# A change to a kernel

A Trainium2 kernel in Tile. Each change is traced through the code before it is run; then its result is given, and at the end why.

## The inputs

From the reference program:

~~~python
D_MODEL = 1024
BATCH = 1
SEQ = 1024
DEPTH = 1
MEM_LEN = 256
N_MIXERS = 4
GROUP_WIDTH = D_MODEL // N_MIXERS
DIL_HEADS = 4
DIL_HEAD_DIM = GROUP_WIDTH // DIL_HEADS
DIL_BRANCHES = ((128, 1), (512, 4), (2048, 16))
ATTN_BLOCK = 128
RET_HEADS = 4
RET_DK = GROUP_WIDTH // RET_HEADS
RET_DV = GROUP_WIDTH // RET_HEADS
RET_CHUNK = 128
GLA_HEADS = 4
GLA_DV = GROUP_WIDTH // GLA_HEADS
GLA_DK = GLA_DV // 2
GLA_GATE_RANK = 16
GLA_TAU = 16.0
GLA_CHUNK = 64
S5_CH = 16
S5_GROUPS = GROUP_WIDTH // S5_CH
S5_STATE = 64
S5_DT_MIN = 1e-3
S5_DT_MAX = 1e-1
MEM_HEADS = 4
MEM_HEAD_DIM = D_MODEL // MEM_HEADS
D_FF = (8 * D_MODEL + 767) // 768 * 256
DEEPNORM_ALPHA = (2 * DEPTH) ** 0.25
DEEPNORM_BETA = (8 * DEPTH) ** -0.25
LN_EPS = 1e-5
NEG_INF = -1e30
D_IN = sum(IN_SIZES)
kernel_name = 'hybrid_dilated_ret_gla_s5_block'
_first_inputs = setup_inputs
_narrow_inputs = setup_inputs
~~~

The reference program's inputs, by name, type and shape:

~~~text
x: float32 [1, 1024, 1024]
mem: float32 [1, 256, 1024]
w_in: float32 [1, 1024, 2832]
ret_gn_g: float32 [1, 256]
gla_w_gate: float32 [1, 16, 128]
gla_b_gate: float32 [1, 128]
gla_gn_g: float32 [1, 256]
s5_a_re: float32 [1, 16, 64]
s5_a_im: float32 [1, 16, 64]
s5_log_dt: float32 [1, 16]
s5_b_re: float32 [1, 16, 64, 16]
s5_b_im: float32 [1, 16, 64, 16]
s5_c_re: float32 [1, 16, 16, 64]
s5_c_im: float32 [1, 16, 16, 64]
s5_d: float32 [1, 16, 16]
s5_w_glu: float32 [1, 256, 256]
s5_b_glu: float32 [1, 256]
w_mix_out: float32 [1, 1024, 1024]
ln_mix_g: float32 [1, 1024]
ln_mix_b: float32 [1, 1024]
w_mem_q: float32 [1, 1024, 1024]
w_mem_kv: float32 [1, 1024, 2048]
w_mem_o: float32 [1, 1024, 1024]
ln_mem_g: float32 [1, 1024]
ln_mem_b: float32 [1, 1024]
w_ff_gate: float32 [1, 1024, 2816]
w_ff_up: float32 [1, 1024, 2816]
w_ff_down: float32 [1, 2816, 1024]
ln_ff_g: float32 [1, 1024]
ln_ff_b: float32 [1, 1024]
~~~

## The kernel

This version passes the check below. Parts that the changes do not touch are left out, as marked.

~~~python
import math
from contextlib import ExitStack
import numpy as np
import concourse.bass as bass
import concourse.tile as tile
from concourse import mybir
F32 = mybir.dt.float32
F32R = mybir.dt.float32r
I32 = mybir.dt.int32
U8 = mybir.dt.uint8
BF16 = mybir.dt.bfloat16
AF = mybir.ActivationFunctionType
ALU = mybir.AluOpType
PSUM = bass.MemoryType.PSUM
P = 128
S = 1024
NT = S // P
D = 1024
KC = D // P
DFF = 2816
NFF = DFF // P
ALPHA = 2.0 ** 0.25
EPS = 1e-5
# ... lines 24 to 33 stand in the diff
        self.tc, self.nc, self.a, self.es = tc, tc.nc, a, ctx
        self.c4 = ctx.enter_context(tc.tile_pool(name="c4", bufs=C4))
        self.cst = ctx.enter_context(tc.tile_pool(name="cst", bufs=1))
        self.sp = ctx.enter_context(tc.tile_pool(name="sp", bufs=4))
        self.wp = ctx.enter_context(tc.tile_pool(name="wp", bufs=1))
        self.psx = ctx.enter_context(ExitStack())
        self.ps = self.psx.enter_context(tc.tile_pool(name="ps", bufs=2, space=PSUM))
        dr = ctx.enter_context(tc.tile_pool(name="ydr", bufs=1, space=bass.MemoryType.DRAM))
        self.ydr = [dr.tile([P, 1024], F32, tag=f"ydr{k}", name=f"ydr{k}") for k in range(9)]
# ... lines 43 to 50 stand in the diff
        self.alt = 0
        self.pe, self.pinned = None, False
        self.wq, self.wi = [], []
        self.t, self.items, self.fi, self.fg = {}, [], 0, None
        z = self.zero = self.half("zero")
        self.nc.gpsimd.memset(z, 0.0)
        self.nc.scalar.activation(out=self.small("warm", [P, 1], bufs=1), in_=z[:, :1], func=AF.Square)
    def pin(self, i):
        if self.pinned and self.pe is not None:
            self.order(i, self.pe)
        self.pe = i
        return i
    def mm(self, *a, **k):
        return self.pin(self.nc.tensor.matmul(*a, **k))
    def tp(self, out, in_):
        return self.pin(self.nc.tensor.transpose(out, in_, self.ident))
    def bank(self, s, n=512):
        return self.ps.tile([P, n], F32, tag="ps", name=self.nm(s))
    def tr(self, s):
        return self.ps.tile([P, 4, P], F32, tag="tr", name=self.nm(s))
    def two(self, s):
        return self.ps.tile([P, 1024], F32, tag="pd", name=self.nm(s))
    def next_w(self, ahead=3):
        while self.wq and len(self.wi) <= ahead:
            self.wi.append(self.loadw(*self.wq.pop(0)))
        return self.wi.pop(0)
    def item(self, name, gen, srcs):
        self.items.append((name, gen, srcs))
# ... lines 79 to 90 left out
    def weave(self, mixer, limit, rate=1.0):
        at = {it[0]: i for i, it in enumerate(self.items)}
# ... lines 93 to 106 left out
    def nm(self, s):
        self.n += 1
        return f"{s}{self.n}"
    def const(self, name, shape, dt=F32, pool=None):
        t = (pool or self.cst).tile(shape, dt, tag=name, name=self.nm(name))
        self.nc.sync.dma_start(t, self.a[name])
        return t
    def big(self, s, dt=F32):
        t = self.c4.tile([P, 1024], dt, tag="c4", name=self.nm(s))
        i = self.nc.gpsimd.memset(t[:, 0:2].bitcast(F32), 0.0)
        if self.touch is not None:
            self.order(i, self.touch)
        self.touch = i
        return t
    def half(self, s, dt=F32):
        return self.sp.tile([P, 512], dt, tag="t2", name=self.nm(s))
    def small(self, s, shape, dt=F32, bufs=4):
        return self.sp.tile(shape, dt, tag=s, name=self.nm(s), bufs=bufs)
    def split(self, hi, lo, src):
        return (self.nc.scalar.copy(out=hi, in_=src),
                self.nc.vector.tensor_tensor(out=lo, in0=src, in1=hi.bitcast(F32), op=ALU.subtract))
    def split_all(self, parts):
        for hi, lo, src in parts:
            self.nc.scalar.copy(out=hi, in_=src)
        for hi, lo, src in parts:
            self.last = self.nc.vector.tensor_tensor(out=lo, in0=src, in1=hi.bitcast(F32), op=ALU.subtract)
    def loadw(self, src, n=1024):
        raw = self.wp.tile([P, WCH], F32, tag="wraw", name=self.nm("wraw"), bufs=3)
        load = self.nc.sync.dma_start(raw[:, :n], src)
        hi = self.wp.tile([P, WCH], F32R, tag="whi", name=self.nm("whi"), bufs=4)
        lo = self.wp.tile([P, WCH], F32R, tag="wlo", name=self.nm("wlo"), bufs=4)
        self.last_load = (load, *self.split(hi[:, :n], lo[:, :n], raw[:, :n]))
# ... lines 139 to 147 left out
    def mm3(self, out, l, r, start, stop, **k):
        mm = self.mm
        mm(out, l[0], r[0], start=start, stop=False, **k)
        mm(out, l[0], r[1], start=False, stop=False, **k)
        mm(out, l[1], r[0], start=False, stop=stop, **k)
# ... lines 153 to 157 left out
    def rsqrt(self, v, n, s):
# ... lines 159 to 164 left out
        if n == 1:
            for last in (False, True):
                ts(out=t, in0=y, scalar1=y, scalar2=v, op0=ALU.mult, op1=ALU.mult)
                if last:
# ... lines 169 to 174 left out
        for last in (False, True):
            nc.vector.tensor_tensor(out=t, in0=y, in1=y, op=ALU.mult)
            nc.vector.tensor_tensor(out=t, in0=t, in1=v, op=ALU.mult)
            if last:
# ... lines 179 to 185 left out
    def bcast_row(self, name):
        t = self.big(name)
        self.gate(self.nc.sync.dma_start(t, self.a[name]), self.last)
        return t
    def residual(self, x, sl, i, ps, scale):
        if i == 0:
            self.acc[id(x)] = self.small("lnacc", [P, 8], bufs=9)
        a = self.acc[id(x)]
        return self.nc.vector.scalar_tensor_tensor(out=x[:, sl], in0=x[:, sl], scalar=scale, in1=ps, op0=ALU.mult,
                                                   op1=ALU.add, accum_out=a[:, i:i + 1])
    def layer_norm(self, x, g, b, n):
        nc = self.nc
        m = self.small("lnm", [P, 1])
        nc.vector.tensor_reduce(out=m, in_=self.acc.pop(id(x))[:, :n], axis=mybir.AxisListType.X, op=ALU.add)
        nc.vector.tensor_scalar(out=m, in0=m, scalar1=-1.0 / D, scalar2=None, op0=ALU.mult)
        sq = self.half("sq").bitcast(BF16)
        v = self.small("lnv", [P, 1])
        nc.scalar.activation(out=sq, in_=x, func=AF.Square, bias=m, scale=1.0, accum_out=v)
        nc.vector.tensor_scalar(out=v, in0=v, scalar1=1.0 / D, scalar2=EPS, op0=ALU.mult, op1=ALU.add)
# ... lines 205 to 216 stand in the diff
                                 accum_out=s[:, i:i + 1])
        nc.vector.tensor_scalar(out=m, in0=a[:, 0:1], scalar1=a[:, 1:2], scalar2=-1.0 / D, op0=ALU.add, op1=ALU.mult)
        nc.vector.tensor_scalar(out=t, in0=m, scalar1=c, scalar2=None, op0=ALU.subtract)
        nc.vector.tensor_scalar(out=t, in0=t, scalar1=t, scalar2=-1.0, op0=ALU.mult, op1=ALU.mult)
        for i in range(2):
            nc.vector.scalar_tensor_tensor(out=x[:, h[i]], in0=x[:, h[i]], scalar=m, in1=g[:, h[i]], op0=ALU.add,
                                           op1=ALU.mult)
        nc.vector.tensor_scalar(out=v, in0=s[:, 0:1], scalar1=s[:, 1:2], scalar2=1.0 / D, op0=ALU.add, op1=ALU.mult)
        nc.vector.tensor_scalar(out=v, in0=v, scalar1=t, scalar2=EPS, op0=ALU.add, op1=ALU.add)
        rs = self.rsqrt(v, 1, "ln")
        if tt < NT - 1:
            nc.scalar.mul(out=x, in_=x, mul=rs)
            nc.gpsimd.tensor_tensor(out=x, in0=x, in1=b, op=ALU.add)
            nc.sync.dma_start(out[tt], x)
        else:
            for i in range(2):
                nc.vector.scalar_tensor_tensor(out=x[:, h[i]], in0=x[:, h[i]], scalar=rs, in1=b[:, h[i]], op0=ALU.mult,
                                               op1=ALU.add)
                nc.sync.dma_start(out[tt][:, h[i]], x[:, h[i]])
# ... lines 236 to 244 left out
    def new_xT(self, s, ks=range(4)):
        return [{k: self.big(s, F32R) for k in ks} for _ in range(2)]
# ... lines 247 to 249 left out
    def mem_load(self):
        m = [[], []]
        for i in range(2):
            raw = self.wp.tile([P, WCH], F32, tag="wraw", name=self.nm("wraw"), bufs=3)
            self.gate(self.nc.sync.dma_start(raw[:, :1024], self.a["memT"][i]), self.last)
            hi, lo = self.big("memh", F32R), self.big("meml", F32R)
            self.split(hi, lo, raw[:, :1024])
            m[0].append(hi)
            m[1].append(lo)
        self.memT = m
    def fill_kv(self):
        m = self.memT
        mem = lambda k: [m[i][k // 4][:, (k % 4) * 256:(k % 4) * 256 + 256] for i in range(2)]
        self.KT = [[self.big("KT", F32R) for _ in range(2)] for _ in range(2)]
        for f in range(8):
            w = self.next_w()
            ps = self.bank("kt", 256)
            for k in range(KC):
                self.mm3(ps, [x[:, k * P:(k + 1) * P] for x in w], mem(k), k == 0, k == KC - 1)
                if k == KC - 1:
                    sl = slice((f % 4) * 256, (f % 4) * 256 + 256)
                    self.split(self.KT[0][f // 4][:, sl], self.KT[1][f // 4][:, sl], ps)
                yield 0.33
        self.V = [[self.big("V", F32R) for _ in range(2)] for _ in range(2)]
        for cg in range(2):
            w = [self.next_w() for _ in range(4)]
            sl = slice(cg * 512, (cg + 1) * 512)
            for mt in range(2):
                ps = self.bank("v")
                for k in range(KC):
                    self.mm3(ps, [x[:, mt * P:(mt + 1) * P] for x in mem(k)],
                             [x[:, (k % 2) * 512:(k % 2) * 512 + 512] for x in w[k // 2]], k == 0, k == KC - 1)
                    if k == KC - 1:
                        self.split(self.V[0][mt][:, sl], self.V[1][mt][:, sl], ps)
                    yield 0.65
    def load_y(self, k):
        raw = self.big("yraw")
        self.gate(self.nc.sync.dma_start(raw, self.ydr[k]), self.late)
        return raw
    def mix_pre(self, hf, anchor):
        raw = [self.big("yraw") for _ in range(2)]
        for k in range(4, 8):
            self.gate(self.nc.sync.dma_start(raw[k // 2 - 2][:, (k % 2) * 512:(k % 2) * 512 + 512],
                                             self.ydr[k][:, hf * 512:(hf + 1) * 512]), anchor)
        self.yT.append(self.new_xT("yT", (2, 3)))
        for k in range(2):
            self.split(self.yT[hf][0][2 + k], self.yT[hf][1][2 + k], raw[k])
    def y_lhs(self, k, tt):
        return [x[:, (tt % 4) * P:(tt % 4 + 1) * P] for x in self.kT(self.yT[tt // 4], k)]
    def mix_part(self, tt, c, w, ks, scale, acc):
        ps = self.bank("mx")
        for k in ks:
            r = [x[:, (k % 2) * 512:(k % 2) * 512 + 512] for x in w[(k - ks[0]) // 2]]
            self.mm3(ps, self.y_lhs(k, tt), r, k == ks[0], k == ks[-1])
            if k == ks[-1]:
                sl = slice(c * 512, (c + 1) * 512)
                if acc:
                    i = self.residual(self.X[tt], sl, c, ps, scale)
                    self.mark = self.mark or i
                else:
                    self.nc.vector.scalar_tensor_tensor(out=self.X[tt][:, sl], in0=self.X[tt][:, sl], scalar=scale,
                                                        in1=ps, op0=ALU.mult, op1=ALU.add)
            yield 0.65
    def fill_mixcd(self):
        self.X = []
        for tt in range(NT):
            self.X.append(self.big("X"))
            self.gate(self.nc.sync.dma_start(self.X[tt], self.a["x"][tt]), self.last)
        for c in range(2):
            w = [self.next_w() for _ in range(2)]
            for tt in range(NT):
                yield from self.mix_part(tt, c, w, range(4, 8), ALPHA, False)
    def fill_mixab(self):
        g, b = self.bcast_row("ln_mix_g"), self.bcast_row("ln_mix_b")
        w = [self.next_w() for _ in range(4)]
        self.x1T = [None, None]
        self.mark = None
        for tt in range(NT):
            if tt % 4 == 0:
# ... lines 329 to 332 left out
                for k in range(4):
                    hi, lo = self.kT(self.yT[hf], k)
                    hi = self.split(hi, lo, yab[k][:, hf * 512:(hf + 1) * 512])[0]
# ... lines 336 to 339 left out
            self.layer_norm(self.X[tt], g, b, 2)
            if tt == 1:
                self.x1T[0] = self.new_xT("x1T")
            if 2 <= tt < 6:
                self.transpose_x(self.X[tt - 2], self.x1T[0], tt - 2)
                yield 0.9
    def fill_q(self, hf, h):
        xT = self.x1T[hf]
        q = self.t[f"q{hf}{h}"] = [self.big("q", F32R) for _ in range(2)]
        ps = self.two("q")
        for f in range(2):
            w = self.next_w()
            for k in range(KC):
                self.mm3(ps[:, f * 512:(f + 1) * 512], [x[:, k * P:(k + 1) * P] for x in w], self.kT(xT, k),
# ... lines 354 to 357 left out
    def mem_scores(self, q, h):
        nc = self.nc
        pp = [self.bank("s").rearrange("p (t m) -> p t m", t=2) for _ in range(2)]
        ps = [pp[t // 2][:, t % 2, :] for t in range(4)]
        for t in range(4):
            for f in range(2):
                ft = 2 * h + f
                self.mm3(ps[t], [x[:, f * 512 + t * P:f * 512 + t * P + P] for x in q],
# ... lines 366 to 368 left out
        for i in range(2):
            nc.vector.tensor_reduce(out=nb[:, 2 * i:2 * i + 2], in_=pp[i], axis=mybir.AxisListType.X, op=ALU.max)
        nc.vector.tensor_scalar(out=nb, in0=nb, scalar1=-1.0 / 16, scalar2=None, op0=ALU.mult)
        pm = self.big("pm").rearrange("p (t m) -> p t m", t=4)
        for t in range(4):
            nc.scalar.activation(out=pm[:, t, :], in_=ps[t], func=AF.Exp,
                                 bias=nb[:, t:t + 1], scale=1.0 / 16, accum_out=l[:, t:t + 1])
# ... lines 376 to 378 left out
    def mem_turn(self, pm):
        pT = [self.big("pT", F32R) for _ in range(2)]
        ps = [self.tr("pt") for _ in range(2)]
# ... lines 382 to 384 left out
        for mt in range(2):
            sl = slice(mt * 512, (mt + 1) * 512)
            self.split(pT[0][:, sl], pT[1][:, sl], ps[mt].rearrange("p a b -> p (a b)"))
        return pT
    def mem_pv(self, pT, h):
        o = [self.big("oT", F32R) for _ in range(2)]
        ps = self.two("pv")
        ps = [ps[:, :512], ps[:, 512:]]
        for dt in range(2):
            for mt in range(2):
                c = h * 256 + dt * P
                self.mm3(ps[dt], [self.V[i][mt][:, c:c + P] for i in range(2)],
# ... lines 397 to 399 left out
    def mem_heads(self, hf):
# ... lines 401 to 411 left out
        o.append(self.mem_pv(pT, 0))
# ... lines 413 to 418 left out
        o.append(self.mem_pv(pT, 1))
# ... lines 420 to 422 left out
        o.append(self.mem_pv(pT, 2))
# ... lines 424 to 427 left out
        w, ps = [self.next_w() for _ in range(4)], self.two("wo")
# ... lines 429 to 434 left out
        o.append(self.mem_pv(pT, 3))
        for i in range(2):
            oT[i].append(o[3][i])
# ... lines 438 to 444 left out
    def xt(self, t):
        if self.xr is None:
            self.transpose_x(self.X[t], self.x1T[t // 4], t)
        else:
            self.x2_turn(t)
    def x2_turn(self, t):
        th, c0 = t // 4, (t % 4) * P
        for kh in range(2):
            if t % 4 == 0:
                self.xr[kh, th] = [self.big("xr") for _ in range(2)]
            ps = self.tr("xt")
            for k in range(4):
                kk = 4 * kh + k
                self.tp(ps[:, k, :], self.X[t][:, kk * P:(kk + 1) * P])
# ... lines 459 to 463 left out
    def x2_version(self, name, src):
        v = self.xv[name] = [[self.big("xv", F32R) for _ in range(2)] for _ in range(2)]
        for kp in range(2):
            self.split(v[0][kp], v[1][kp], src[kp])
    def x2_sums(self):
        tt = lambda e, o, a, b, op: [e.tensor_tensor(out=o[i], in0=a[i], in1=b[i], op=op) for i in range(2)]
        v = self.nc.vector
        b11, b12, b21, b22 = [self.xr[q] for q in ((0, 0), (0, 1), (1, 0), (1, 1))]
        tt(v, b11, b12, b11, ALU.subtract)
        self.x2_version("T1", b11)
        tt(v, b11, b22, b11, ALU.subtract)
        self.x2_version("T2", b11)
        self.qu = [self.big(n) for n in ("gq", "gu2")]
        tt(v, b12, b22, b12, ALU.subtract)
        self.x2_version("B22", b22)
        tt(v, b21, b21, b11, ALU.subtract)
        self.x2_version("T3", b12)
        self.x2_version("T4", b21)
        self.xr = None
    def o_part(self, ps, oT, w, t, ks):
        for k in ks:
            lhs = [oT[i][k // 2][:, (k % 2) * 512 + t * P:(k % 2) * 512 + t * P + P] for i in range(2)]
            r = [x[:, (k % 2) * 512:(k % 2) * 512 + 512] for x in w[k // 2]]
            self.mm3(ps[:, t * 512:(t + 1) * 512], lhs, r, k == 0, k == KC - 1)
    def fill_o(self, hf):
# ... lines 489 to 492 left out
        for c in range(2):
            if c:
                w = [self.next_w() for _ in range(4)]
            for t in range(4) if c else (2, 0, 3):
                tt = 4 * hf + t
                if t == 0 and not c:
                    for i in range(2):
                        self.o_part(pair, oT, w, i, range(6, KC))
                    for i in range(2):
                        self.residual(self.X[tt + i], slice(0, 512), 0, pair[:, i * 512:(i + 1) * 512], ALPHA)
# ... lines 503 to 506 left out
                ps = self.bank("wo")
                for k in range(KC):
                    lhs = [oT[i][k // 2][:, (k % 2) * 512 + t * P:(k % 2) * 512 + t * P + P] for i in range(2)]
                    r = [x[:, (k % 2) * 512:(k % 2) * 512 + 512] for x in w[k // 2]]
                    self.mm3(ps, lhs, r, k == 0, k == KC - 1)
                    if k == KC - 1:
                        self.residual(self.X[tt], slice(c * 512, (c + 1) * 512), c, ps, ALPHA)
                        if c:
                            self.layer_norm(self.X[tt], *self.lnm, 2)
                            self.nc.sync.dma_start(self.xdr[tt], self.X[tt])
# ... lines 517 to 538 left out
    def down_sums(self, i):
        nc = self.nc
        raw = [self.big("dw") for _ in range(2)]
        for r, f in zip(raw, (i, i + NPAIR)):
            nc.sync.dma_start(r, self.a["w_down"][f])
        (b11, b12), (b21, b22) = [(q[:, :512], q[:, 512:]) for q in raw]
        for n, o, x, y in (("T1", b11, b12, b11), ("T3", b12, b22, b12), ("T2", b22, b22, b11), ("T4", b21, b21, b22)):
            nc.gpsimd.tensor_tensor(out=o, in0=x, in1=y, op=ALU.subtract)
            nc.sync.dma_start(self.tdr[i][n], o)
    def versions(self, *raws):
        hi = self.wp.tile([P, WCH], F32R, tag="whi", name=self.nm("whi"), bufs=4)
        lo = self.wp.tile([P, WCH], F32R, tag="wlo", name=self.nm("wlo"), bufs=4)
        for c, raw in zip((0, 512), raws) if len(raws) > 1 else ((0, raws[0]),):
            n = raw.shape[-1]
            self.split(hi[:, c:c + n], lo[:, c:c + n], raw)
        return hi, lo
    def gu_stream(self):
        nc, g = self.nc, self.nc.gpsimd
        wt = lambda: self.wp.tile([P, WCH], F32, tag="wraw", name=self.nm("wraw"), bufs=3)
# ... lines 558 to 560 left out
        def sub(o, x, y, op=ALU.subtract):
            g.tensor_tensor(out=o, in0=x, in1=y, op=op)
        for i in range(NFIRST):
            for q in range(2):
                yield self.versions(load(wt(), i, q))
        for i in range(NPAIR):
            r11 = load(wt(), i, 0)
            if i >= NFIRST:
                yield self.versions(r11)
# ... lines 570 to 572 left out
            s1 = new("gs")
            sub(s1, r21, r22, ALU.add)
            if i >= NFIRST:
                yield self.versions(r12)
            s2 = new("gs")
            sub(s2, s1, r11)
            yield self.versions(s1)
            sub(r21, r11, r21)
            sub(r12, r12, s2)
            yield self.versions(s2)
            yield self.versions(r12)
            yield self.versions(r21)
            yield self.versions(r22)
    def more_v(self, n):
        while len(self.vi) < n:
            v = next(self.vs, None)
            if v is None:
                break
            self.vi.append(v)
    def next_v(self, ahead=2):
        self.more_v(ahead + 1)
        return self.vi.pop(0)
    def gu_prod(self, ps, name, start):
        w, x = self.next_v(), self.xv[name]
        for m in range(2):
            for k in range(4):
                c = m * 512 + k * P
                self.mm3(ps[m], [q[:, c:c + P] for q in w], [q[k // 2][:, (k % 2) * 512:(k % 2) * 512 + 512] for q in x],
                         start and k == 0, k == 3, skip_group_check=True)
            yield m
    def gu_first(self, i, e1=None, mid=None):
        nc, e1 = self.nc, e1 or self.big("ge")
        c, h = [self.bank("gc") for _ in range(2)], self.half("h")
        for m in self.gu_prod(c, "B11", True):
            nc.scalar.copy(out=e1[:, m * 512:m * 512 + 512], in_=c[m])
        if mid:
            mid()
        for m in self.gu_prod(c, "B21", False):
# ... lines 611 to 614 left out
        return e1, h
    def gu_rest(self, i, e1, h):
        nc, v, g = self.nc, self.nc.vector, self.nc.gpsimd
        a, b = [[self.bank(q) for _ in range(2)] for q in ("ga", "gb")]
        q, u = self.qu if i == 0 else [self.big(n) for n in ("gq", "gu2")]
        H = lambda t, m: t[:, m * 512:m * 512 + 512]
        tt = lambda e, o, x, y, op=ALU.add: e.tensor_tensor(out=o, in0=x, in1=y, op=op)
        def finish(t, m, src):
            tt(v, H(t, m), src[m], H(t, m))
            if m == 0:
                nc.scalar.activation(out=H(t, 0), in_=H(t, 0), func=AF.Silu)
            else:
                tt(v, H(t, 0), H(t, 0), H(t, 1), ALU.mult)
        for m in self.gu_prod(b, "T1", True):
            tt(v, H(q, m), b[m], H(e1, m))
        for m in self.gu_prod(a, "T2", True):
            tt(v, H(u, m), a[m], H(e1, m))
        for m in self.gu_prod(b, "B22", False):
            finish(u, m, b)
        for m in self.gu_prod(a, "T3", False):
            finish(q, m, a)
        a11, a21, a22, a12 = h, H(u, 0), H(q, 0), H(e1, 0)
        d = self.hdr[i]
# ... lines 638 to 671 stand in the diff
        self.psx.close()
        self.ps = self.psx.enter_context(self.tc.tile_pool(name="pf", bufs=8, space=PSUM, reuse_waits="tile"))
        self.bank = lambda s: self.ps.tile([P, 512], F32, tag="b", name=self.nm(s))
        self.tr = lambda s: self.bank(s).rearrange("p (a b) -> p a b", a=4)
        e = [self.big("ge") for _ in range(NFIRST)]
        f = [self.gu_first(0, e[0])]
        self.xt(6)
        def mid():
            self.xt(7)
            self.g0 = [self.big(n) for n in ("gr", "gr", "gs", "gs")]
            self.x2_sums()
        f.append(self.gu_first(1, e[1], mid))
        f.append(self.gu_first(2, e[2]))
        for i in range(NPAIR):
            if i >= 2:
                self.down_sums(i - 2)
            self.gu_rest(i, *(f[i] if i < NFIRST else self.gu_first(i)))
        self.xv = None
        self.X = []
        for t in range(NT):
# ... lines 692 to 742 stand in the diff
        self.xh[k], self.xl[k] = self.big("xh", F32R), self.big("xl", F32R)
        for hf in range(2):
            sl = slice(hf * 512, (hf + 1) * 512)
            i = (eng.dma_start(raw[:, sl], self.a["xT"][k][:, sl]), nc.scalar.copy(out=self.xh[k][:, sl], in_=raw[:, sl]),
                 nc.vector.tensor_tensor(
                     out=self.xl[k][:, sl], in0=raw[:, sl], in1=self.xh[k][:, sl].bitcast(F32), op=ALU.subtract))
            if k < 2:
                self.chain(i)
                if hf == 0:
                    self.w0.append(self.next_w(0))
                    self.chain(self.last_load)
    def chain(self, ins):
        if self.prev is not None:
            for i, e in zip(ins, self.prev):
                self.order(i, e)
        self.prev = ins
    def xm(self, k, sl):
        return [self.xh[k][:, sl], self.xl[k][:, sl]]
    def proj_first(self):
# ... lines 762 to 764 left out
        acc = [self.two("p0"), self.two("p0"), [self.bank("p0"), self.bank("p0")]]
        acc = [[a[:, :512], a[:, 512:]] for a in acc[:2]] + acc[2:]
        warm = self.tr("warm").rearrange("p a b -> p (a b)")
        for _ in range(4):
# ... lines 769 to 773 left out
        with ExitStack() as es:
# ... lines 775 to 777 left out
            for k in range(KC):
# ... lines 779 to 783 left out
                for f in range(3):
                    for hf in range(2):
                        c = (k % 2 * 384 if k >= 2 else 0) + f * P
                        self.mm3(acc[f][hf], [x[:, c:c + P] for x in w],
                                 self.xm(k, slice(hf * 512, (hf + 1) * 512)), k == 0, k == KC - 1)
            self.s5_setup()
        self.su = []
        for f in range(2):
# ... lines 792 to 795 left out
            self.su.append(t)
            self.nc.sync.dma_start(self.sur[f][:, 3 * P:], t)
        t = self.big("gq")
        for hf in range(2):
            self.last = self.nc.scalar.copy(out=t[:, hf * 512:(hf + 1) * 512], in_=acc[2][hf])
        self.nc.sync.dma_start(self.ydr[8], t)
    def ev_q(self, name):
        t = [None, None]
        self.t[name] = t
        def evac(hf, ps):
            if hf == 0:
                t[:] = [self.big("q", F32R) for _ in range(2)]
            sl, r = slice(hf * 512, (hf + 1) * 512), [slice(0, 64), slice(64, 128)]
            self.split_all([[t[h][r[h], sl], t[h][r[1 - h], sl], ps[r[h]]] for h in range(2)])
        return evac
    def ev_k(self, name):
        res = [None, None, None]
        self.t[name] = res
        def evac(hf, ps):
# ... lines 815 to 817 left out
            sl = slice(hf * 512, (hf + 1) * 512)
            r = [slice(0, 64), slice(64, 128)]
# ... lines 820 to 823 left out
    def ev_fm(self, name, i):
        def evac(hf, ps):
            if hf == 0:
                self.t.setdefault(name, {})[i] = self.big(name)
            self.last = self.copy(self.t[name][i][:, hf * 512:(hf + 1) * 512], ps)
        return evac
    def fill_fm(self, evacs, pre=None):
        if pre:
            pre()
        for evac in evacs:
            w = self.next_w()
            for hf in range(2):
                ps = self.bank("fm")
                for k in range(KC):
                    self.mm3(ps, [x[:, k * P:(k + 1) * P] for x in w], self.xm(k, slice(hf * 512, (hf + 1) * 512)),
# ... lines 839 to 842 left out
    def fill_v(self, name, n):
        c = 4 if n == 256 else 3
        w = [self.next_w() for _ in range(-(-KC // c))]
        out = []
        for tt in range(NT):
            if tt % 4 == 0:
                out.append(self.big(name))
            ps = self.bank(name, n)
            for k in range(KC):
                self.mm3(ps, self.xm(k, slice(tt * P, (tt + 1) * P)),
                         [x[:, (k % c) * n:(k % c + 1) * n] for x in w[k // c]], k == 0, k == KC - 1)
                if k == KC - 1:
                    o = out[tt // 4][:, (tt % 4) * 256:(tt % 4 + 1) * 256]
                    if n > 256:
                        self.last = self.nc.scalar.copy(out=o, in_=ps[:, :256])
                        self.nc.scalar.copy(out=self.glow[:, tt, :], in_=ps[:, 256:])
                    else:
                        self.last = self.centred(o, ps)
                    self.t[name] = [out[q // 4][:, (q % 4) * 256:(q % 4 + 1) * 256] for q in range(tt + 1)]
                yield 0.34
    def centred(self, out, src):
# ... lines 864 to 866 left out
        nc.vector.tensor_reduce(out=m, in_=g(src), axis=mybir.AxisListType.X, op=ALU.add)
        nc.vector.tensor_scalar(out=m, in0=m, scalar1=-1.0 / 64, scalar2=None, op0=ALU.mult)
        return nc.vector.tensor_tensor(out=g(out), in0=g(src), in1=m.unsqueeze(2).to_broadcast([P, 4, 64]), op=ALU.add)
    def dilated(self, f):
        nc = self.nc
        yield from ("dv", f"q{f}", f"k{f}")
        q, k, v = self.t[f"q{f}"], self.t[f"k{f}"], self.t["dv"]
        Z = []
        for h in range(2):
            z = self.big("Z")
            nc.sync.dma_start(z, self.a["dil_bias"][2 * f + h])
            Z.append(z)
        pb, tb = [self.big("dp") for _ in range(2)], [self.big("dpT") for _ in range(3)]
        y = self.big("ya")
        st, l, o, rl = {}, {}, {}, {}
        def scores(j):
# ... lines 883 to 886 left out
            s = st[j] = self.two("ds")
            for c0 in range(0, n, 512):
                c1 = min(n, c0 + 512)
                r, qt = slice(64 * h, 64 * h + 64), slice(i * P, (i + 1) * P)
# ... lines 891 to 894 left out
            nc.vector.tensor_tensor_reduce(out=p[:, :n], in0=s[:, :n], in1=Z[h][:, 1024 - n:],
                                           scale=0.125, scalar=-3e38, op0=ALU.add, op1=ALU.max, accum_out=m)
            nc.vector.tensor_scalar(out=m, in0=m, scalar1=-1.0, scalar2=None, op0=ALU.mult)
            nc.scalar.activation(out=p[:, :n], in_=p[:, :n], func=AF.Exp, bias=m, scale=1.0,
                                 accum_out=l[i][:, h:h + 1])
        def turn(j):
            i = j // 2
            p, pT, t = pb[j % 2], tb[j % 3], st.pop(j)
# ... lines 903 to 908 left out
        def values(i):
            if i % 4 == 0:
                o[i // 4], rl[i // 4] = self.tr("do"), self.half("drl")
# ... lines 912 to 919 left out
        def back(q):
            t, r = self.tr("dy"), self.half("dr")
# ... lines 922 to 940 left out
    def silu_gate(self, g, gn):
        nc = self.nc
        for f in range(2):
            for hf in range(2):
                x = g[f][:, hf * 512:(hf + 1) * 512]
                t = self.half("gate")
                nc.scalar.activation(out=t, in_=x, func=AF.Tanh, scale=0.5)
# ... lines 948 to 950 left out
    def head_turn(self, s):
        x = self.half("oT").rearrange("p (z a n) -> p z a n", z=2, a=2)[:, 0]
        self.nc.scalar.copy(out=x, in_=s[:, :, 256:384])
        return x
    def head_part(self, tt, oT, view, xo):
# ... lines 956 to 963 left out
        sl = slice((tt % 4) * 256, (tt % 4 + 1) * 256)
        last = nc.scalar.copy(out=view(x[:, sl]), in_=src)
        sq = self.hsq[:, sl]
        nc.scalar.activation(out=view(sq), in_=src, func=AF.Square)
        nc.vector.tensor_reduce(out=v[:, (tt % 4) * 4:(tt % 4) * 4 + 4], in_=sq.rearrange("p (g e) -> p g e", e=64),
                                axis=mybir.AxisListType.X, op=ALU.add)
        return last
    def head_norm(self, x, v, scale=None):
# ... lines 972 to 975 left out
        s4 = lambda q: q.unsqueeze(1).to_broadcast([P, 4, 4])
        if scale is not None:
            nc.vector.tensor_tensor(out=g4(v), in0=g4(v), in1=s4(scale[1]), op=ALU.mult)
        nc.vector.tensor_scalar(out=v, in0=v, scalar1=1.0 / 64, scalar2=EPS, op0=ALU.mult, op1=ALU.add)
        rs = self.rsqrt(v, 16, "hn")
        if scale is not None:
            nc.vector.tensor_tensor(out=g4(rs), in0=g4(rs), in1=s4(scale[0]), op=ALU.mult)
        return nc.vector.tensor_tensor(out=x3, in0=x3, in1=b16(rs), op=ALU.mult)
    def head_out(self, x, gate, y, hf):
        sl = slice(hf * 512, (hf + 1) * 512)
# ... lines 986 to 993 left out
    def retention(self):
# ... lines 995 to 998 left out
        self.gate(nc.sync.dma_start(dec[:, :526], self.a["ret_dec"]), self.last)
        kd, g128, sc = dec[:, 512:516], dec[:, 516:518], (dec[:, 518:522], dec[:, 522:526])
        R = self.big("R")
        self.gate(nc.gpsimd.memset(R[:, :128], 0.0), self.last)
        kdt = [self.big("kdt") for _ in range(2)]
# ... lines 1004 to 1014 left out
        for tt in range(NT - 1):
            if tt + 1 < NT - 1:
# ... lines 1017 to 1023 left out
        for tt in range(NT - 1):
            for f in range(2):
                a, b = tt * P + f * 64, (tt + 1) * P + f * 64
                last = nc.vector.scalar_tensor_tensor(out=R[:, b:b + 64], in0=R[:, a:a + 64], scalar=g128[:, f:f + 1],
# ... lines 1028 to 1034 left out
        self.mix_pre(0, last)
        y = [self.big("yb") for _ in range(2)]
        st, xo = {}, {}
        def scores(tt):
            sl = slice(tt * P, (tt + 1) * P)
            s = self.two("rs").rearrange("p (a n) -> p a n", a=2)
            for h in range(4):
                r = slice(64 * (h % 2), 64 * (h % 2) + 64)
                c = (h // 2) * P
                self.mm(s[:, h % 2, c:c + P], k[h // 2][r, sl], q[h // 2][r, sl], start=True, stop=True)
            w = self.half("rw")
            nc.vector.tensor_tensor(out=w.rearrange("p (a n) -> p a n", a=2), in0=s[:, :, :256],
                                    in1=dec[:, :512].rearrange("p (a n) -> p a n", a=2), op=ALU.mult)
            st[tt] = s, w
        def values(tt):
            sl = slice(tt * P, (tt + 1) * P)
            s, w = st.pop(tt)
            for i in range(2 if tt else 1):
                for h in range(4):
                    a, j = h % 2, h // 2
                    r, c = slice(64 * a, 64 * a + 64), (a * 2 + j) * P
# ... lines 1056 to 1061 left out
            st[tt] = self.head_turn(s)
        def back(tt):
            self.late = self.head_part(tt, st.pop(tt), lambda o: o.rearrange("p (j a e) -> p a j e", j=2, a=2), xo)
# ... lines 1065 to 1068 left out
        for tt in range(NT):
            if tt + 1 < NT:
# ... lines 1071 to 1078 left out
        end = back(NT - 1)
# ... lines 1080 to 1084 left out
    def gla(self):
# ... lines 1086 to 1099 left out
        for i in range(2):
            ps = self.two("gz")[:, :512]
            sl = slice(i * 512, (i + 1) * 512)
            self.mm(ps, wg, gT[:16, sl], start=True, stop=True)
            z = self.half("gz")
            nc.scalar.activation(out=z, in_=ps, func=AF.Abs, bias=bg, scale=1.0)
            nc.scalar.activation(out=z, in_=z, func=AF.Exp, scale=-1.0)
            nc.scalar.activation(out=z, in_=z, func=AF.Ln, bias=1.0, scale=1.0)
            nc.vector.tensor_scalar(out=la[:, sl], in0=ps, scalar1=bg, scalar2=0.0, op0=ALU.add, op1=ALU.min)
            anchor = nc.vector.tensor_tensor(out=la[:, sl], in0=la[:, sl], in1=z, op=ALU.subtract)
# ... lines 1110 to 1114 left out
        qi, ke, kd = [self.big("qi") for _ in range(2)], None, la
        nc.scalar.activation(out=eb, in_=b, func=AF.Exp, scale=1.0 / 16)
        for i in range(2):
            self.gate(nc.gpsimd.memset(qi[i], 0.0), anchor)
        for h in range(4):
            r = slice(32 * h, 32 * h + 32)
# ... lines 1121 to 1123 left out
        nc.scalar.activation(out=ke, in_=b, func=AF.Exp, scale=-1.0 / 16)
# ... lines 1125 to 1127 left out
        dcy = self.small("gdcy", [P, 16], bufs=1)
        nc.scalar.activation(out=dcy, in_=b3[:, :, 63], func=AF.Exp, scale=1.0 / 16)
        nc.vector.tensor_tensor(out=la.rearrange("p (c n) -> p c n", n=64), in0=bl.to_broadcast([P, 16, 64]),
                                in1=b3, op=ALU.subtract)
        nc.scalar.activation(out=la, in_=la, func=AF.Exp, scale=1.0 / 16)
# ... lines 1133 to 1144 left out
        R = self.big("gR")
        self.gate(nc.gpsimd.memset(R[:, :64], 0.0), anchor)
        for c in range(15):
            r = slice(64 * (c % 2), 64 * (c % 2) + 64)
# ... lines 1149 to 1161 left out
        y = [self.big("yc") for _ in range(2)]
        att = self.big("gatt")
        self.gate(nc.gpsimd.memset(att, 0.0), anchor)
        st, xo = {}, {}
        def scores(tt):
            sl = slice(tt * P, (tt + 1) * P)
            s = self.two("gs").rearrange("p (a n) -> p a n", a=2)
            for h in range(4):
                r = slice(64 * (h // 2), 64 * (h // 2) + 64)
# ... lines 1171 to 1174 left out
            st[tt] = s, w
        def values(tt):
            s, w = st.pop(tt)
# ... lines 1178 to 1181 left out
            for e in range(2):
                for h in range(4):
                    a, j = h // 2, h % 2
                    r, c = slice(64 * a, 64 * a + 64), (2 * tt + e) * 64
                    self.mm(s[64 * j:64 * j + 64, a, 256 + 64 * e:320 + 64 * e], R[r, c:c + 64], qi[j][r, c:c + 64],
                            start=False, stop=e == 1, tile_position=(64 * a, 64 * j))
            st[tt] = self.head_turn(s)
        def back(tt):
            self.head_part(tt, st.pop(tt), lambda o: o.rearrange("p (a c) -> p a c", a=2), xo)
# ... lines 1191 to 1195 left out
        for tt in range(NT):
            if tt + 1 < NT:
# ... lines 1198 to 1205 left out
        back(NT - 1)
# ... lines 1207 to 1209 left out
    def exp_precise(self, x, n, s):
# ... lines 1211 to 1217 left out
        v.tensor_scalar(out=k, in0=k, scalar1=M, scalar2=None, op0=ALU.subtract)
# ... lines 1219 to 1228 left out
    def sincos(self, ph, m, fh, fl, sn, cs, anchor=None):
# ... lines 1230 to 1233 left out
        v.tensor_scalar(out=sn, in0=ph, scalar1=M, scalar2=M, op0=ALU.add, op1=ALU.subtract)
        v.tensor_tensor(out=ph, in0=ph, in1=sn, op=ALU.subtract)
        v.tensor_tensor(out=sn, in0=fl, in1=m, op=ALU.mult)
        v.tensor_tensor(out=ph, in0=ph, in1=sn, op=ALU.add)
        v.tensor_scalar(out=sn, in0=ph, scalar1=M, scalar2=M, op0=ALU.add, op1=ALU.subtract)
        v.tensor_tensor(out=ph, in0=ph, in1=sn, op=ALU.subtract)
        v.scalar_tensor_tensor(out=cs, in0=ph, scalar=-1.0, in1=ph, op0=ALU.mult, op1=ALU.max)
        self.nc.scalar.activation(out=sn, in_=ph, func=AF.Sin, scale=6.283185)
        self.nc.scalar.activation(out=cs, in_=cs, func=AF.Sin, scale=-6.283185, bias=self.halfpi)
    def s5_setup(self):
        nc = self.nc
        v = nc.vector
        keep = ("fh", "fl", "r8")
        def t(q, *sh):
            if q in keep:
                return self.small("s5" + q, [P] + list(sh), bufs=1)
# ... lines 1250 to 1259 left out
        v.tensor_scalar(out=k, in0=k, scalar1=M, scalar2=None, op0=ALU.subtract)
# ... lines 1261 to 1268 left out
        v.tensor_scalar(out=fh, in0=fh, scalar1=3072.0, scalar2=None, op0=ALU.subtract)
        v.tensor_tensor(out=fl, in0=f, in1=fh, op=ALU.subtract)
# ... lines 1271 to 1297 left out
        v.tensor_tensor(out=fi, in0=fi, in1=x, op=ALU.subtract)
# ... lines 1299 to 1305 left out
        v.tensor_tensor(out=bb[0], in0=bb[0], in1=y, op=ALU.subtract)
# ... lines 1307 to 1314 left out
        for g in range(2):
            r = slice(64 * g, 64 * g + 64)
# ... lines 1317 to 1319 left out
    def s5_powers(self, src, t0, j0, neg, s, eng):
# ... lines 1321 to 1324 left out
        for i in range(2):
# ... lines 1326 to 1334 left out
            for g in range(2):
                r = slice(64 * g, 64 * g + 64)
                o = w4[r, :, :, 16 * g:16 * g + 16]
                if i == 0:
                    v.tensor_tensor(out=o, in0=a4[r], in1=b4[r], op=ALU.subtract)
                elif neg:
                    v.scalar_tensor_tensor(out=o, in0=a4[r], scalar=-1.0, in1=b4[r], op0=ALU.mult, op1=ALU.subtract)
                else:
                    v.tensor_tensor(out=o, in0=a4[r], in1=b4[r], op=ALU.add)
            out.append(w)
        return out
    def s5_tables(self, h):
# ... lines 1347 to 1351 left out
        for i in range(2):
# ... lines 1353 to 1360 left out
            Vw.append(o)
# ... lines 1362 to 1365 left out
        ks = self.half("sKt")
# ... lines 1367 to 1373 left out
        self.s5t.append((Vw, K.rearrange("p (b a c) -> p a b c", a=4, b=2), Cp))
# ... lines 1375 to 1388 left out
    def s5_scan(self, h, Vw, D, rot):
# ... lines 1390 to 1399 left out
        z, zz, s, xs = [self.big("s5z") for _ in range(4)]
        zr, zi, ta, tb = r3(z[:, :512]), r3(z[:, 512:]), r3(zz[:, :512]), r3(zz[:, 512:])
        tt = lambda o, a, b, op: v.tensor_tensor(out=o, in0=a, in1=b, op=op)
# ... lines 1403 to 1413 left out
        tt(zi, zi, tb, ALU.subtract)
# ... lines 1415 to 1419 left out
        lo, hi = slice(0, P - 1), slice(1, P)
        tt(ta, cs, sr, ALU.mult)
        tt(tb, sn, si, ALU.mult)
        tt(xr[:, :, hi], ta[:, :, lo], tb[:, :, lo], ALU.subtract)
# ... lines 1424 to 1436 left out
    def s5_outer(self, h, yp, Cp, X):
# ... lines 1438 to 1440 left out
        tt = lambda o, a, b, op: v.tensor_tensor(out=o, in0=a, in1=b, op=op)
        for tq in range(2):
            for t in range(4):
                for i in range(2):
                    for jj in range(4):
                        self.mm(yp[32 * jj:32 * jj + 32, tq, t, :], C4[i][:, jj, 4 * tq + t, :], X[i][:, jj, :],
                                start=False, stop=i == 1 and t == 3, tile_position=(0, 32 * jj))
        for tq in range(2):
            sl = slice(tq * 512, (tq + 1) * 512)
            yv, u = self.half("s5y"), self.half("s5u")
# ... lines 1451 to 1455 left out
            nc.scalar.activation(out=u, in_=u, func=AF.Tanh, scale=0.7978845608028654)
            v.scalar_tensor_tensor(out=su[:, sl], in0=u, scalar=1.0, in1=yv, op0=ALU.add, op1=ALU.mult)
    def s5_glu(self, D):
        nc, v, g2 = self.nc, self.nc.vector, self.su
        y = D[0:2]
        for f in range(2):
# ... lines 1462 to 1464 left out
            for tq in range(2):
                sl = slice(tq * 512, (tq + 1) * 512)
                for k in range(2):
                    self.mm(ps[:, sl], self.wglu[:, k, f * P:(f + 1) * P], g2[k][:, sl], start=k == 0, stop=k == 1)
            for tq in range(2):
                sl = slice(tq * 512, (tq + 1) * 512)
                th = self.half("s5t")
# ... lines 1472 to 1543 left out
    def items_all(self):
        a = self.a
        dv = [(a["w_dv"][i][:, :min(3, KC - 3 * i) * 272], min(3, KC - 3 * i) * 272) for i in range(3)]
# ... lines 1547 to 1602 left out
def host(i):
# ... lines 1604 to 1624 left out
    for nm in ("ln_mix", "ln_mem", "ln_ff"):
# ... lines 1626 to 1642 left out
    st = lambda q: q.reshape(8, 2, 64, -1).transpose(1, 2, 0, 3).reshape(P, -1)
# ... lines 1644 to 1664 left out
~~~

## The check

Each version is built for the chip and then run in the instruction-level simulator with its race detector on. The run must end, and the outputs must be finite and agree with the reference within bounds. A version can fail by a data race, a semaphore race, a deadlock, NaN or inf, wrong values, a read of memory that it has not written, or a refusal by the build. The simulator fills memory that was never written with NaN and refuses most reads of bytes that still belong to an earlier tile. Tile gives a tile its slot at its first write; tiles of one tag take their slots in the order in which the code first writes them, while other ready work may be reordered; a deadlock over slots is found when the kernel is built.

## Change 1, to the kernel above

~~~diff
--- before.py
+++ after.py
@@ -24,10 +24,8 @@
 WCH = 1024
 C4 = 37
 NPAIR = NFF // 2
-NST = NPAIR - 2
 NFIRST = 3
 HV = ("A11", "A12", "A22", "S1", "S2", "S3", "S4")
-HC = ("A11", "A12", "A21", "A22")
 SUW = 1024 + 3 * P
 class Kernel:
     def __init__(self, ctx, tc, a):
@@ -43,8 +41,8 @@
         self.sur = [dr.tile([P, SUW], F32, tag=f"sur{k}", name=f"sur{k}") for k in range(2)]
         dt = lambda n, w: dr.tile([P, w], F32, tag=n, name=n)
         self.xdr = [dt(f"xdr{t}", 1024) for t in range(NT)]
-        self.hdr = [{q: dt(f"h{q}{i}", 512) for q in (HV if i < NST else HC)} for i in range(NPAIR)]
-        self.tdr = [{q: dt(f"t{q}{i}", 512) for q in ("T1", "T2", "T3", "T4")} for i in range(NST)]
+        self.hdr = [{q: dt(f"h{q}{i}", 512) for q in HV} for i in range(NPAIR)]
+        self.tdr = [{q: dt(f"t{q}{i}", 512) for q in ("T1", "T2", "T3", "T4")} for i in range(NPAIR)]
         self.n = 0
         self.touch = None
         self.acc = {}
@@ -205,12 +203,11 @@
         rs = self.rsqrt(v, 1, "ln")
         nc.vector.scalar_tensor_tensor(out=x, in0=x, scalar=m, in1=g, op0=ALU.add, op1=ALU.mult)
         nc.vector.scalar_tensor_tensor(out=x, in0=x, scalar=rs, in1=b, op0=ALU.mult, op1=ALU.add)
-    def last_norm(self, tt, g, b, out):
+    def last_norm(self, tt, g, b, out, h):
         nc, x = self.nc, self.X[tt]
         a = self.acc.pop(id(x))
         c, m, t, v = [a[:, i:i + 1] for i in range(2, 6)]
         sq, s = self.half("sq").bitcast(BF16), a[:, 6:8]
-        h = [slice(0, 512), slice(512, 1024)]
         nc.vector.tensor_scalar(out=c, in0=a[:, 0:1], scalar1=-1.0 / 512, scalar2=None, op0=ALU.mult)
         for i in range(2):
             nc.scalar.activation(out=sq[:, h[i]], in_=x[:, h[i]], func=AF.Square, bias=c, scale=1.0,
@@ -638,34 +635,29 @@
         st = lambda n, t: nc.sync.dma_start(d[n], t)
         st("A11", a11)
         st("A22", a22)
-        if i < NST:
-            s1, s2, s3, s4 = H(q, 1), self.half("s2"), H(u, 1), H(e1, 1)
-            tt(g, s1, a21, a22)
-            st("S1", s1)
-            tt(g, s2, s1, a11, ALU.subtract)
-            st("S2", s2)
-            tt(g, s3, a11, a21, ALU.subtract)
-            st("S3", s3)
-        else:
-            st("A21", a21)
+        s1, s2, s3, s4 = H(q, 1), self.half("s2"), H(u, 1), H(e1, 1)
+        tt(g, s1, a21, a22)
+        st("S1", s1)
+        tt(g, s2, s1, a11, ALU.subtract)
+        st("S2", s2)
+        tt(g, s3, a11, a21, ALU.subtract)
+        st("S3", s3)
         for m in self.gu_prod(a, "T4", False):
             finish(e1, m, a)
         st("A12", a12)
-        if i < NST:
-            tt(g, s4, a12, s2, ALU.subtract)
-            st("S4", s4)
-    def down_stream(self):
-        nc = self.nc
-        wd = self.a["w_down"]
-        for an, bn in self.DOWN:
-            for i in range(NST):
-                r = self.wp.tile([P, WCH], F32, tag="wraw", name=self.nm("wraw"), bufs=3)
-                nc.sync.dma_start(r[:, :512], self.hdr[i][an])
-                b = self.tdr[i][bn] if bn[0] == "T" else wd[i + (bn[1] == "2") * NPAIR][
-                    :, (bn[2] == "2") * 512:(bn[2] == "2") * 512 + 512]
-                nc.sync.dma_start(r[:, 512:], b)
-                yield self.versions(r)
-    DOWN = [("S1", "T1"), ("A11", "B11"), ("S2", "T2"), ("S4", "B22"), ("S3", "T3"), ("A22", "T4"), ("A12", "B21")]
+        tt(g, s4, a12, s2, ALU.subtract)
+        st("S4", s4)
+    def down_raw(self, i, an, bn):
+        nc, r = self.nc, self.wp.tile([P, WCH], F32, tag="wraw", name=self.nm("wraw"), bufs=3)
+        nc.sync.dma_start(r[:, :512], self.hdr[i][an])
+        b = self.tdr[i][bn] if bn[0] == "T" else self.a["w_down"][i + (bn[1] == "2") * NPAIR][
+            :, (bn[2] == "2") * 512:(bn[2] == "2") * 512 + 512]
+        nc.sync.dma_start(r[:, 512:], b)
+        return r
+    def down_stream(self, names):
+        for an, bn in names:
+            for i in range(NPAIR):
+                yield self.versions(self.down_raw(i, an, bn))
     def ffn(self, out):
         nc = self.nc
         self.vi, self.vs = [], self.gu_stream()
@@ -692,51 +684,46 @@
             self.X.append(self.big("X"))
             nc.sync.dma_start(self.X[t], self.xdr[t])
         g, b = self.bcast_row("ln_ff_g"), self.bcast_row("ln_ff_b")
-        self.vs = self.down_stream()
-        hs = [slice(0, 512), slice(512, 1024)]
-        def product(ps, start, evict):
-            for i in range(NST):
+        self.vs = self.down_stream([("A11", "B11"), ("S2", "T2"), ("A12", "B21"), ("S1", "T1"), ("S4", "B22"),
+                                    ("S3", "T3")])
+        hs, X, kept = [slice(0, 512), slice(512, 1024)], self.X, []
+        def keep(i):
+            raw = self.down_raw(i, "A22", "T4")
+            kept.append([self.big("dv", F32R) for _ in range(2)])
+            self.split(*kept[-1], raw)
+        def add(x, sl, ps, scale):
+            nc.vector.scalar_tensor_tensor(out=x[:, sl], in0=x[:, sl], scalar=scale, in1=ps, op0=ALU.mult, op1=ALU.add)
+        def product(ps, start, evict, ahead=()):
+            for i in range(NPAIR):
                 w = self.next_v()
+                if i in ahead:
+                    keep(len(kept))
                 for j in range(4):
                     self.mm3(ps[j], [q[:, j * P:(j + 1) * P] for q in w], [q[:, 512:] for q in w],
-                             start and i == 0, i == NST - 1, skip_group_check=True)
-                    if i == NST - 1:
-                        x, sl, scale = evict(j)
-                        nc.vector.scalar_tensor_tensor(out=x[:, sl], in0=x[:, sl], scalar=scale, in1=ps[j],
-                                                       op0=ALU.mult, op1=ALU.add)
-        L = []
-        def last(i, f, q):
-            hv, wv = [[self.big("dv", F32R) for _ in range(2)] for _ in range(2)]
-            raw = [self.big("dr") for _ in range(2)]
-            for t in range(2):
-                nc.sync.dma_start(raw[0][:, hs[t]], self.hdr[i][f"A{t + 1}{q}"])
-            nc.sync.dma_start(raw[1], self.a["w_down"][f])
-            self.split(*hv, raw[0])
-            self.split(*wv, raw[1])
-            L.append((hv, wv))
-        X = self.X
+                             start and i == 0, i == NPAIR - 1, skip_group_check=True)
+                    if i == NPAIR - 1:
+                        evict(j, ps[j])
+        def low(j, ps):
+            self.residual(X[j], hs[1], 1, ps, 1.0)
+            self.last_norm(j, g, b, out, hs)
+        def high(j, ps):
+            self.residual(X[4 + j], hs[1], 0, ps, 1.0)
+            add(X[4 + j], hs[0], ps, ALPHA)
+        ac = [self.bank("da") for _ in range(4)]
+        product(ac, True, lambda j, ps: add(X[j], hs[0], ps, ALPHA))
+        product(ac, False, lambda j, ps: add(X[j], hs[1], ps, ALPHA))
         r = [self.bank("dr") for _ in range(4)]
-        product(r, True, lambda j: (X[4 + j], hs[1], ALPHA))
-        ac = [self.bank("da") for _ in range(4)]
-        product(ac, True, lambda j: (X[j], hs[0], ALPHA))
-        last(NST, NST, 1)
-        product(ac, False, lambda j: (X[j], hs[1], ALPHA))
-        last(NST, NST + NPAIR, 2)
-        product(r, False, lambda j: (X[j], hs[1], 1.0))
-        last(NST + 1, NST + 1, 1)
-        product(ac, False, lambda j: (X[4 + j], hs[1], 1.0))
-        last(NST + 1, NST + 1 + NPAIR, 2)
-        product(ac, False, lambda j: (X[4 + j], hs[0], ALPHA))
+        product(r, True, lambda j, ps: self.residual(X[j], hs[0], 0, ps, 1.0))
         r = [self.bank("dr") for _ in range(4)]
-        product(r, True, lambda j: (X[j], hs[0], 1.0))
-        for tt in range(NT):
-            for nh in range(2):
-                ps = self.bank("dn")
-                for i, (hv, wv) in enumerate(L):
-                    self.mm3(ps, [x[:, tt * P:(tt + 1) * P] for x in hv], [x[:, hs[nh]] for x in wv],
-                             i == 0, i == len(L) - 1)
-                self.residual(X[tt], hs[nh], nh, ps, 1.0)
-            self.last_norm(tt, g, b, out)
+        product(r, True, lambda j, ps: add(X[4 + j], hs[1], ps, ALPHA), (2, 5, 8))
+        product(r, False, low, (1, 4, 7, 10))
+        product(ac, False, high, (2, 5, 8, 10))
+        for j in range(4):
+            ps = self.bank("dn")
+            for i, q in enumerate(kept):
+                self.mm3(ps, [x[:, j * P:(j + 1) * P] for x in q], [x[:, 512:] for x in q], i == 0, i == NPAIR - 1)
+            self.residual(X[4 + j], hs[0], 1, ps, 1.0)
+            self.last_norm(4 + j, g, b, out, hs[::-1])
     def load_xk(self, k, eng):
         nc = self.nc
         raw = self.big("xraw")
~~~

### Trace

Step 1. The diff, hunk by hunk.
- Constants: `NST` (9) and `HC` go. `NPAIR` = 22 // 2 = 11 stays, and so does `NFIRST` = 3.
- DRAM tiles: `self.hdr` gets all seven `HV` names for i = 0..10. `self.tdr` grows from 9 dicts to 11, each with T1..T4 of [128, 512].
- `last_norm` takes the half slices `h` as an argument.
- `gu_rest`: S1, S2, S3 and S4 are now formed and stored for every i, and the A21 store goes.
- `down_raw` is new: a `wraw` tile filled from `hdr` and from `tdr` or `w_down`. `down_stream(names)` runs over 11 indices instead of 9.
- `ffn` tail: six streamed products, eleven `keep` calls into tag `c4`, PSUM banks of tag `b`, then a final product over `kept`.

Step 2. Algebra. Read A_tq as token half t, K half q, and B_qn as K half q, column half n. `down_sums` gives T1 = B12-B11, T3 = B22-B12, T2 = B22-T1 and T4 = B21-T2, each in place and in an order that reads old values where they are needed. `gu_rest` gives S1 = A21+A22, S2 = S1-A11, S3 = A11-A21, S4 = A12-S2. The required results are:
C11 = A11B11 + A12B21
C12 = A11B11 + S2T2 + S1T1 + S4B22
C22 = A11B11 + S2T2 + S3T3 + S1T1
C21 = A11B11 + S2T2 + S3T3 + A22T4

Step 3. Do the evictions form those sums?
- Product 1 puts A11B11 into `ac`, and X[j] hs[0] = ALPHA x + that.
- Product 2 adds S2T2, and X[j] hs[1] = ALPHA x + both.
- Product 3 puts A12B21 in `r`, added to X[j] hs[0] with scale 1.0: C11 is complete, sum column 0.
- Product 4 puts S1T1 into a new `r`, and X[4+j] hs[1] = ALPHA x + it.
- Product 5 adds S4B22, and `low` adds both to X[j] hs[1]: C12 is complete, column 1.
- Product 6 adds S3T3 to `ac`. `high` completes C22 in column 0 and gives hs[0] ALPHA x + the sum.
- The tail adds A22T4 to X[4+j] hs[0], column 1: C21.
The stream's name list has this same order. The algebra is right, provided every operand holds its data.

Step 4. Do the norm's columns agree with its halves? For X[4+j], column 0 is the sum of hs[1], and the call passes `hs[::-1]`, so `h[0]` is hs[1]. `c` = -a[:,0]/512 is then minus the mean of h[0], as for X[j] with `hs`. The `lnacc` entry is made at i == 0 in both paths before column 1 is written. This agrees, the split store at tt = 7 included, since it writes both halves by `h[i]`.

Step 5. Counts. Six names times 11 is 66 items, and six products each call `next_v` 11 times, so the stream runs dry exactly. With `ahead=2` at most three versions are queued: after the pop, one in use and two waiting, against four `whi`/`wlo` slots. `keep` runs at (2,5,8), (1,4,7,10) and (2,5,8,10), which is 3 + 4 + 4 = 11 with indices 0..10. The last product's stop condition `i == NPAIR - 1` = 10 matches `len(kept)` = 11.

Step 6. Slots of `c4`: eight X, g and b, and 22 kept tiles make 32 of 37. The earlier `ge`, `gq`, `dw` tiles are last used before the tail, so they can be released. `kept` takes its raw from `wraw`, whose readers are just the two split instructions. No slot cycle shows.

Step 7. PSUM. `ac` takes 4 banks and the first `r` 4, which is 8. The second `r` needs the first's banks, whose last readers are the `residual` evictions of product 3. `dn` needs four banks in turn, available from the second `r` after `low`. Each accumulation has a bank to itself, the start flag falls only on `start and i == 0`, and the continued groups `ac` and `r` add where bits are set. The vector reads of partial sums leave the bits alone, as the Trainium skill's PSUM page states. Nothing is lost here.

Step 8. `gu_rest` for i = 9 and 10. s1 = H(q,1), s3 = H(u,1), s4 = H(e1,1). `finish(e1, 1, a)` last uses H(e1,1) before `tt(g, s4, a12, s2, ...)` writes it. q's and u's second halves are consumed in `finish` before S1 and S3. The operands are SBUF tiles, legal for GpSimd. `hdr[9]` and `hdr[10]` now have all of A11, A12, A22, S1..S4 stored, so the whole `HV` side has writers.

Step 9. Who writes `tdr[9]` and `tdr[10]`? The only printed writer is `nc.sync.dma_start(self.tdr[i][n], o)` in `down_sums(i)`. Its caller is the unchanged loop in `ffn`:
`for i in range(NPAIR):` / `if i >= 2:` / `self.down_sums(i - 2)`.
By hand: i = 0 and 1 call nothing; i = 2 calls `down_sums(0)`; i = 6 calls `down_sums(4)`; i = 10, the last, calls `down_sums(8)`. So T sums exist for 0..8, exactly the old nine. After the loop come `self.xv = None`, the X loads, the two row broadcasts and `self.vs = self.down_stream(...)`, with no call for 9 or 10.

Step 10. Could a left-out line supply them? The lines between the hunks at 638..671 and 692 are all printed. Left-out lines are the same as before, when `tdr` had 9 entries, and a call with index 9 would have raised an index error there. No writer exists for the eight tiles `tdr[9]` and `tdr[10]`, T1..T4.

Step 11. The first reader. Product 1 uses A11 and B11, and `w_down[9]` and `w_down[10]` are inputs, so it is clean. Product 2 streams ("S2", "T2"). At i = 8 it reads `tdr[8]["T2"]`, written. At i = 9, `nc.sync.dma_start(r[:, 512:], b)` reads `tdr[9]["T2"]`, a DRAM tile that nothing has written. T1, T3 and, through `keep(9)` and `keep(10)`, T4 follow. Were the read let through, NaN would pass through `split` into `ac` and the output, but the unwritten read comes before that.

Step 12. Weighing. Algebra, slot counts, banks and norm columns all hold. The one fault is certain on every schedule: the T sums for pairs 9 and 10 are read but never made. The forecast is a read of never-written memory, first at `tdr[9]["T2"]`. NaN in the output would be its downstream form.

Verdict before the run: it reads memory that it has not written, or goes out of bounds (chance of passing: 3 in 100).

### Result

The version produced NaN or inf.

~~~text
NonfiniteError: tT29_205 has 65536 nan elements, 100%
~~~

## Trying a fix

Steps 9 to 11 found this fault. The message's `tT29` is `t{q}{i}` for T2 and pair 9, and 65536 is the whole [128, 512] tile. The repair must call `down_sums` for pairs 9 and 10 before `down_stream` or `keep` reads them.

~~~diff
--- before.py
+++ after.py
@@ -680,4 +680,6 @@
             self.gu_rest(i, *(f[i] if i < NFIRST else self.gu_first(i)))
         self.xv = None
+        for i in range(NPAIR - 2, NPAIR):
+            self.down_sums(i)
         self.X = []
         for t in range(NT):
~~~

All 44 tiles of `tdr` now have a writer ahead of their first reader: the loop makes pairs 0 to 8, the new lines 9 and 10. The four extra `dw` tiles in tag `c4` come when the FFN operands have had their last use, before the tail's 32 tiles, and wait only on their own loads, subtractions and stores. The remaining risk is a second fault in the reworked tail; its algebra, counts and banks hold by hand. Chance of passing: 88 in 100.

The patched version passed the check.

The run confirms that `down_sums` for pairs 9 and 10 was the missing piece; the patched version was not run on a chip. The patch cures the fault and gives up no part of the change. The forecast's "wait only on their own loads, subtractions and stores" is false: `big` also takes a slot of `c4` and orders its memset behind the previous one. The calls could also stand just before `self.xv = None`.

## Why change 1 failed

The deciding rule, from the code and the check's text, is that each scratch tile must be written before it is read. Before the change `NST` = `NPAIR - 2` set both the size of `tdr` and the products' loops, and the lag in `self.down_sums(i - 2)` matched it, so every T sum that was read had been made. A chip would be harmed too (not run): the code never computes these operands, so whatever bytes lay in DRAM would enter the products.

The trace in hindsight. The cause was right, but the form of the report was not: the trace forecast a refused read of unwritten memory, and the check reported NaN. Steps 9 to 11 decided it. Step 11, "the unwritten read comes before that", holds as to the place, since the message names the unwritten tile itself. Step 12 and the verdict are false as to the kind of report: no refusal of the read came, and the non-finite check fired. Step 12, "NaN in the output would be its downstream form", was not put to the test: the NaN reported stands in the unwritten tile itself, and not in an output. The pass of the patched version agrees with steps 2 to 8 on algebra, counts, slots and banks in the simulator.

To carry over. When a change widens a consumer loop and its scratch DRAM tiles from one count to another, run the producer's loop to its last trip, lag such as `i - 2` included, and check that it writes every new index that the consumer reads. In this simulator an unwritten DRAM tile can be reported as NaN in that tile.
